# A change to a kernel

A Trainium2 kernel in Tile. Each change is traced through the code before it is run; then its result is given, and at the end why.

## The inputs

From the reference program:

~~~python
D_MODEL = 1024
BATCH = 1
SEQ = 1024
DEPTH = 1
D_MIX = 1024
POOL_WINDOWS = (2, 4, 8, 16)
POOL_WIDTH = 512
POOL_GROUP = POOL_WIDTH // len(POOL_WINDOWS)
N_HEADS = 8
N_KV_HEADS = 2
HEAD_DIM = 64
ATTN_WIDTH = N_HEADS * HEAD_DIM
KV_WIDTH = N_KV_HEADS * HEAD_DIM
N_IDX_HEADS = 8
IDX_DIM = 64
TOPK_MAX = 256
ROPE_THETA = 10000.0
Q_BLOCK = 128
EPS = 1e-6
SPLITS = (POOL_WIDTH, POOL_WIDTH, ATTN_WIDTH, KV_WIDTH, KV_WIDTH, ATTN_WIDTH,
          N_IDX_HEADS * IDX_DIM, IDX_DIM, N_IDX_HEADS)
D_IN_PROJ = 2888
kernel_name = "hybrid_pool_dsa_parallel_heads"
_drawn_inputs = setup_inputs
def setup_inputs(seed: int = 0) -> dict:
    key = jax.random.key(seed)
    ks = jax.random.split(key, 12)
    f32 = jnp.float32
    x = jax.random.normal(ks[0], (BATCH, SEQ, D_MODEL), f32)
    c = jax.random.normal(ks[1], (BATCH, D_MODEL), f32)
    norm_w = 1.0 + 0.1 * jax.random.normal(ks[2], (DEPTH, D_MODEL), f32)
    w_ada = jax.random.normal(ks[3], (DEPTH, D_MODEL, 3 * D_MODEL), f32) * D_MODEL ** -0.5
    b_ada = 0.01 * jax.random.normal(ks[4], (DEPTH, 3 * D_MODEL), f32)
    w_in = jax.random.normal(ks[5], (DEPTH, D_MODEL, D_IN_PROJ), f32) * D_MODEL ** -0.5
    q_norm_w = 1.0 + 0.1 * jax.random.normal(ks[6], (DEPTH, HEAD_DIM), f32)
    k_norm_w = 1.0 + 0.1 * jax.random.normal(ks[7], (DEPTH, HEAD_DIM), f32)
    w_pool = jax.random.normal(ks[8], (DEPTH, len(POOL_WINDOWS), POOL_GROUP, POOL_GROUP), f32) * POOL_GROUP ** -0.5
    pool_scale = 1.0 + 0.1 * jax.random.normal(ks[9], (DEPTH, POOL_WIDTH), f32)
    w_out = jax.random.normal(ks[10], (DEPTH, D_MIX, D_MODEL), f32) * D_MIX ** -0.5
    return {"x": x, "c": c, "norm_w": norm_w, "w_ada": w_ada, "b_ada": b_ada,
            "w_in": w_in, "q_norm_w": q_norm_w, "k_norm_w": k_norm_w,
            "w_pool": w_pool, "pool_scale": pool_scale, "w_out": w_out}
def setup_inputs(seed=0):
    import zlib
    import numpy as np
    out = dict(_drawn_inputs(seed))
    spreads = {}
    factors = {'b_ada': 5.547, 'q_norm_w': 8.0, 'k_norm_w': 8.0}
    for name, (base, spread) in spreads.items():
        noise = np.random.default_rng([zlib.crc32(name.encode()), seed]).standard_normal(out[name].shape)
        drawn = base * np.exp(spread * noise) if base else spread * noise
        out[name] = __import__('jax').numpy.asarray(drawn.astype(out[name].dtype))
    for name, factor in factors.items():
        out[name] = (out[name] * factor).astype(out[name].dtype)
    return out
~~~

## The kernel

This version passes the check below.

~~~python
from contextlib import ExitStack
import concourse.bass as bass
import concourse.tile as tile
from concourse import mybir
from concourse._compat import with_exitstack
F32 = mybir.dt.float32
F32R = mybir.dt.float32r
BF16 = mybir.dt.bfloat16
U16 = mybir.dt.uint16
I32 = mybir.dt.int32
AF = mybir.ActivationFunctionType
OP = mybir.AluOpType
AX = mybir.AxisListType
PSUM = bass.MemoryType.PSUM
P = 128
S = 1024
NT = 8
NH = 8
TOPK = 256
EPS = 1e-6
NEG = -3.0e38
MASK_NEG = -1.0e30
KVW = 328
NBIG = 35
WBUF = 4
KEYS = 33 * P
WORDER = [0, 9, 10, 11, 12, 13, 14, 15, 16, 1, 2, 3, 4, 5, 6, 7, 8]
SEL_RATE = 1.2
PV_LAG = 2
LEAD_S = 2
LEAD_E = 1
KEY_RATE = 0.6
FILL_RATE = 0.75
SWAP16 = [(i + 16) % 32 for i in range(32)]
@with_exitstack
def hybrid_layer(ctx, tc, xT, cT, nwT, badaT, wada, wq3, wet, wkv, qnw, knw, wpool,
                 pscale, wout, cosT, sinT, cosS, sinS, wcnt, ident_in, rowk, outT):
    nc = tc.nc
    V, A, G, PE = nc.vector, nc.scalar, nc.gpsimd, nc.tensor
    ctx.enter_context(tc.manual_schedule())
    cp = ctx.enter_context(tc.tile_pool(name="const", bufs=1))
    sp = ctx.enter_context(tc.tile_pool(name="small", bufs=2))
    rp = ctx.enter_context(tc.tile_pool(name="ring", bufs=2))
    bp = ctx.enter_context(tc.tile_pool(name="big", bufs=NBIG))
    dp = ctx.enter_context(tc.tile_pool(name="spill", bufs=1, space=bass.MemoryType.DRAM))
    p1 = ctx.enter_context(tc.tile_pool(name="ps1", bufs=4, space=PSUM))
    p2 = ctx.enter_context(tc.tile_pool(name="ps2", bufs=2, space=PSUM))
    cnt = [0]
    def nm(s):
        cnt[0] += 1
        return f"{s}_{cnt[0]}"
    def big(dt=F32, w=1024, s="b"):
        return bp.tile([P, w], dt, tag="b", name=nm(s))
    def ring(tag, shape, dt, bufs, pool=None):
        return (pool or rp).tile(shape, dt, tag=tag, name=nm(tag), bufs=bufs)
    def load(src, w=1024):
        t = ring("ld", [P, w], F32, 2)
        nc.sync.dma_start(t, src)
        return t
    def stage(w=512, parts=P):
        return ring("st", [parts, w], F32, 3)
    def small(s, w, dt=F32, bufs=2):
        return sp.tile([P, w], dt, tag=s, name=nm(s), bufs=bufs)
    def bank(w=512):
        return p1.tile([P, w], F32, tag="m", name=nm("m"))
    def pair():
        return p2.tile([P, 1024], F32, tag="s", name=nm("s"))
    def const(shape, dt, src=None, s="c"):
        t = cp.tile(shape, dt, name=nm(s))
        if src is not None:
            nc.sync.dma_start(t, src)
        return t
    def mm(out, lhsT, rhs, start, stop):
        PE.matmul(out, lhsT, rhs, start=start, stop=stop)
    def split_pool(src, hi, lo):
        G.tensor_scalar(hi, src, 1.0, 1.0, op0=OP.mult, op1=OP.mult)
        G.tensor_tensor(lo, src, hi.bitcast(F32), op=OP.subtract)
    def split_act(src, hi, lo):
        A.copy(hi, src)
        V.tensor_tensor(lo, src, hi.bitcast(F32), op=OP.subtract)
    class Streams:
        def __init__(self):
            self.items = []
        def add(self, gen, rate=1.0):
            self.items.append([gen, rate, 0.0])
        def tick(self):
            for it in list(self.items):
                it[2] += it[1]
                while it[2] >= 1.0:
                    it[2] -= 1.0
                    if next(it[0], self) is self:
                        self.items.remove(it)
                        break
        def drain(self):
            while self.items:
                for it in self.items:
                    it[2] = 1.0 - it[1]
                self.tick()
    side = Streams()
    def run(main):
        for _ in main:
            settle()
            side.tick()
    late = []
    def settle():
        while late:
            late.pop(0)()
    def seq(*gens):
        for g in gens:
            yield from g
    def once(fn, *args):
        fn(*args)
        yield
    c_sb = const([P, 8], F32, cT)
    xt = []
    for j in range(NT):
        t = big(s="xt")
        nc.sync.dma_start(t, xT[j])
        xt.append(t)
        if j == 0:
            ident = const([P, P], F32, ident_in)
    nw_sb = const([P, 8], F32, nwT)
    bada_sb = const([P, 24], F32, badaT)
    ones = const([P, 1], F32)
    G.memset(ones, 1.0)
    eps_sb = const([P, 1], F32)
    G.memset(eps_sb, EPS)
    blk = const([P, 2], F32)
    G.memset(blk, 0.0)
    G.memset(blk[0:64, 0:1], 1.0)
    G.memset(blk[64:128, 1:2], 1.0)
    masks = {}
    for i in range(2):
        n = (i + 1) * P
        m = cp.tile([P, n], BF16, name=nm("mask"))
        G.memset(m, 0.0)
        G.affine_select(m[:, i * P:n], m[:, i * P:n], pattern=[[-1, P]], base=0, channel_multiplier=1,
                        compare_op=OP.is_ge, fill=MASK_NEG)
        masks[i] = m
    keys = const([P, KEYS], U16)
    def key(i):
        o = sum((q + 1) * P for q in range(2, i))
        return keys[:, o:o + (i + 1) * P]
    mod_sb = const([P, 24], F32)
    gs = const([P, 8], F32)
    scb = big(s="scb")
    rsb = big(s="rsb")
    def modulation(w, col):
        m = mod_sb[:, col:col + 1]
        V.scalar_tensor_tensor(w, w, 1.0, scb, op0=OP.mult, op1=OP.mult, accum_out=m)
        V.tensor_tensor(m, m, bada_sb[:, col:col + 1], op=OP.add)
    hhi, hlo = [], []
    whl, ada, q3 = {}, {}, {}
    def lead_loads(j):
        ada[j] = []
        for q in range(2):
            t = big(s="wa")
            nc.sync.dma_start(t, wada[2 * j + q])
            ada[j].append(t)
        if j % 2 == 0:
            q3[j // 2] = load(wq3[j // 2], 768)
    def lead_split(j):
        w = q3[j // 2][:, j % 2 * 384:(j % 2 + 1) * 384]
        whl[j] = (ring("wh", [P, 384], F32R, WBUF), ring("wl", [P, 384], F32R, WBUF))
        split_pool(w, *whl[j])
    def lead_mod(j):
        modulation(ada[j][0], 8 + j)
        V.scalar_tensor_tensor(gs[:, j:j + 1], mod_sb[:, 8 + j:9 + j], 1.0, nw_sb[:, j:j + 1],
                               op0=OP.add, op1=OP.mult)
        modulation(ada[j][1], j)
    def lead_hi(j, ps=None):
        xn = big(s="xn")
        hhi.append(big(F32R, s="hhi"))
        for c in ([slice(0, 512), slice(512, 1024)] if j == 0 else [slice(0, 1024)]):
            if ps is not None:
                V.tensor_tensor(xn[:, c], xt[j][:, c], ps[:, c], op=OP.mult)
            else:
                G.tensor_tensor(xn[:, c], xt[j][:, c], rsb[:, c], op=OP.mult)
            A.activation(xn[:, c], xn[:, c], AF.Identity, scale=gs[:, j:j + 1], bias=mod_sb[:, j:j + 1])
            A.copy(hhi[j][:, c], xn[:, c])
        return xn
    def lead_lo(j, xn):
        hlo.append(big(F32R, s="hlo"))
        V.tensor_tensor(hlo[j], xn, hhi[j].bitcast(F32), op=OP.subtract)
    acc3 = [pair(), pair()]
    acc3c = [bank(), bank()]
    def qcol(e, half):
        if e < 2:
            return acc3[e][:, half * 512:(half + 1) * 512]
        return acc3c[half]
    sc = const([P, 8], F32)
    A.activation(sc, c_sb, AF.Silu)
    warm = const([P, 1], F32)
    A.activation(warm, eps_sb, AF.Sqrt)
    ps_c = [bank(), bank()]
    for b in range(NT):
        PE.transpose(ps_c[b // 4][:, b % 4 * P:(b % 4 + 1) * P], sc[:, b:b + 1].to_broadcast([P, P]), ident)
    for b in range(2):
        V.tensor_copy(scb[:, b * 512:(b + 1) * 512], ps_c[b])
    acc = None
    for j in range(NT):
        sq = big(s="sq")
        A.activation(sq, xt[j], AF.Square)
        if acc is not None:
            V.tensor_tensor(acc, acc, sq, op=OP.add)
        else:
            acc = sq
    for j in range(3):
        lead_loads(j)
    lead_split(0)
    ps_r = bank(8)
    for b in range(NT):
        mm(ps_r[:, b:b + 1], acc[:, b * P:(b + 1) * P], ones, True, True)
    rs = const([P, 8], F32)
    lead_mod(0)
    A.activation(rs, ps_r, AF.Sqrt, scale=1.0 / 1024.0, bias=eps_sb)
    V.reciprocal(rs, rs)
    ps_b = pair()
    for b in range(NT):
        PE.transpose(ps_b[:, b * P:(b + 1) * P], rs[:, b:b + 1].to_broadcast([P, P]), ident)
    xn = lead_hi(0, ps_b)
    A.copy(rsb, ps_b)
    lead_split(1)
    lead_mod(1)
    wk, wkq = [], []
    def load_wk(t):
        n = len(range(3 * t, min(3 * t + 3, NT))) * KVW
        wkq.append((load(wkv[:, 3 * t * KVW:3 * t * KVW + n], n), n))
    def split_wk(t):
        w, n = wkq[t]
        hi, lo = big(F32R, n, "wkh"), big(F32R, n, "wkl")
        split_act(w, hi, lo)
        for q in range(n // KVW):
            wk.append((hi[:, q * KVW:(q + 1) * KVW], lo[:, q * KVW:(q + 1) * KVW]))
    for j in range(NT):
        nxt = None
        lead_lo(j, xn)
        if j + 1 < NT:
            nxt = lead_hi(j + 1)
        if j + 2 < NT:
            lead_split(j + 2)
            lead_mod(j + 2)
        if j + 3 < NT:
            lead_loads(j + 3)
        if 4 <= j < 7:
            load_wk(j - 4)
        if j >= 5:
            split_wk(j - 5)
        whi, wlo = whl[j]
        steps = [(whi, hhi[j], k, h) for k in range(1) for h in range(2)]
        order = [(k, h) for k in range(3) for h in range(2)]
        if j == 0:
            order = [(0, 0), (1, 0), (0, 1), (1, 1), (2, 0), (2, 1)]
        for k, half in order:
            wt, ht = ((whi, hhi[j]), (wlo, hhi[j]), (whi, hlo[j]))[k]
            for e in range(3):
                mm(qcol(e, half), wt[:, e * P:(e + 1) * P], ht[:, half * 512:(half + 1) * 512],
                   j == 0 and k == 0, j == NT - 1 and k == 2)
        xn = nxt
    tabs = {}
    for n, src in (("cos", cosT), ("sin", sinT)):
        tabs[n] = big(s=n)
        nc.sync.dma_start(tabs[n], src)
    cosS_sb = const([P, 8, 64], F32, cosS)
    sinS_sb = const([P, 8, 64], F32, sinS)
    rowk_sb = const([P, 18], F32, rowk)
    qnw_sb = const([P, 1], F32, qnw)
    knw_sb = const([P, 64], F32, knw)
    psc_sb = const([P, 4], F32, pscale)
    wcnt_sb = const([P, 4, 16], F32, wcnt)
    wp_sb = const([P, 4, P], F32, wpool)
    wt_load, wt_split = {}, {}
    def need_load(n):
        if n < 17 and n not in wt_load:
            wt_load[n] = load(wet[WORDER[n]])
    def need_split(c):
        n, kh = c // 2, c % 2
        if n < 17 and c not in wt_split:
            need_load(n)
            wt_split[c] = (ring("wh", [P, 512], F32R, WBUF), ring("wl", [P, 512], F32R, WBUF))
            split_pool(wt_load[n][:, kh * 512:(kh + 1) * 512], *wt_split[c])
    def etile(n, out_cb):
        ps = [bank(), bank()]
        for kh in range(2):
            need_split(2 * n + kh)
            need_split(2 * n + kh + 1)
            need_load(n + 1)
            for half in range(2):
                if half == 1:
                    need_split(2 * n + kh + 2)
                for jj in range(4):
                    j = 4 * kh + jj
                    whi, wlo = wt_split[2 * n + kh]
                    for k, (wt, ht) in enumerate(((whi, hhi[j]), (wlo, hhi[j]), (whi, hlo[j]))):
                        mm(ps[half], wt[:, jj * P:(jj + 1) * P], ht[:, half * 512:(half + 1) * 512],
                           j == 0 and k == 0, j == NT - 1 and k == 2)
                if kh == 1:
                    late.append(lambda half=half: out_cb(half, ps[half]))
                yield
    def rotate(x, n0):
        xs = x[:, n0:]
        n = S - n0
        cos_sb, sin_sb = tabs["cos"][:, n0:], tabs["sin"][:, n0:]
        sw = big(w=n, s="sw")
        V.stream_shuffle(sw, xs, SWAP16)
        yield
        G.tensor_tensor(xs, xs, cos_sb, op=OP.mult)
        G.tensor_tensor(sw, sw, sin_sb, op=OP.mult)
        yield
        V.tensor_tensor(xs, xs, sw, op=OP.add)
    def stack(x, ta, tb):
        A.copy(ta[0:64], x[0:64])
        A.copy(tb[64:128], x[64:128])
        V.tensor_tensor(ta[64:128], x[0:64], ta[0:64].bitcast(F32), op=OP.subtract)
        V.tensor_tensor(tb[0:64], x[64:128], tb[64:128].bitcast(F32), op=OP.subtract)
    def rope_rows(src, out):
        t2 = stage().rearrange("p (s d) -> p s d", s=8)
        s5 = src.rearrange("p s (a h i) -> p s a h i", a=2, h=2)
        t5 = t2.rearrange("p s (a h i) -> p s a h i", a=2, h=2)
        c5 = sinS_sb.rearrange("p s (a h i) -> p s a h i", a=2, h=2)
        for h in range(2):
            for aa in range(2):
                V.tensor_tensor(t5[:, :, aa, h, :], s5[:, :, aa, 1 - h, :], c5[:, :, aa, h, :], op=OP.mult)
        V.tensor_tensor(src, src, cosS_sb, op=OP.mult)
        for d in range(2):
            V.tensor_tensor(out[:, :, d, :], src, t2, op=OP.add)
    def dup_transpose(rows, hi, lo):
        ps = pair()
        for st in range(NT):
            PE.transpose(ps[:, st * P:(st + 1) * P], rows[:, st, :], ident)
        yield
        split_act(ps, hi, lo)
    vrow = big(s="vrow")
    krow = big(s="krow")
    kirow = stage()
    wi = const([P, 8, 8], F32)
    def key_value_rows():
        for st in range(NT):
            ps = bank(KVW)
            for j in range(NT):
                hi, lo = wk[j]
                for k, (ht, wt) in enumerate(((hhi[j], hi), (hlo[j], hi), (hhi[j], lo))):
                    mm(ps, ht[:, st * P:(st + 1) * P], wt, j == 0 and k == 0, j == NT - 1 and k == 2)
            def cb(st=st, ps=ps):
                A.copy(krow[:, st * P:(st + 1) * P], ps[:, 0:128])
                A.copy(vrow[:, st * P:(st + 1) * P], ps[:, 128:256])
                A.copy(kirow[:, st * 64:(st + 1) * 64], ps[:, 256:320])
                A.mul(wi[:, st, :], ps[:, 320:328], 0.125 * 8 ** -0.5)
            late.append(cb)
            if st >= 5:
                need_load(0)
            if st == 6:
                need_split(0)
            yield
    qi = []
    def index_queries(x):
        yield from rotate(x, 256)
        yield
        ta, tb = big(F32R, S - 256, "qi"), big(F32R, S - 256, "qi")
        stack(x[:, 256:], ta, tb)
        qi.extend((ta, tb))
        yield
    qi_x = []
    for e in range(3):
        x = big(s="qix")
        if e < 2:
            A.copy(x, acc3[e])
        else:
            for half in range(2):
                A.copy(x[:, half * 512:(half + 1) * 512], qcol(e, half))
        qi_x.append(x)
    def gate_mods():
        for b in range(NT):
            modulation(load(wada[16 + b]), 16 + b)
            yield
    side.add(seq(*[index_queries(x) for x in qi_x]), 1.4)
    side.add(gate_mods(), 1.0)
    run(key_value_rows())
    settle()
    x3 = big(s="qix")
    ki_hi, ki_lo = big(F32R, s="kih"), big(F32R, s="kil")
    kid = ring("kt", [P, S], F32, 2).rearrange("p (s t d) -> p s t d", s=8, t=2)
    side.add(once(rope_rows, kirow.rearrange("p (s d) -> p s d", s=8), kid))
    run(etile(0, lambda half, ps: A.copy(x3[:, half * 512:(half + 1) * 512], ps)))
    side.drain()
    side.add(seq(dup_transpose(kid.rearrange("p s t d -> p s (t d)"), ki_hi, ki_lo), index_queries(x3)))
    ga_d = dp.tile([P, 4, S], F32, name="ga_d")
    mixp_d = dp.tile([P, 4, S], F32, name="mixp_d")
    def gates(e):
        def cb(half, ps):
            t = stage()
            A.activation(t, ps, AF.Silu)
            late.append(lambda: nc.sync.dma_start(ga_d[:, e, half * 512:(half + 1) * 512], t))
        return etile(1 + e, cb)
    run(gates(0))
    side.drain()
    score = {}
    s23 = big(w=896, s="score")
    score[2], score[3] = s23[:, 0:384], s23[:, 384:896]
    for i in range(4, NT):
        score[i] = big(w=(i + 1) * P, s="score")
    def index_scores():
        for i in (7, 6, 5, 4, 3, 2):
            n = (i + 1) * P
            for h in range(NH):
                ps = pair()
                qh = qi[h][:, i * P - 256:(i + 1) * P - 256]
                for c0 in range(0, n, 512):
                    c1 = min(n, c0 + 512)
                    mm(ps[:, c0:c1], qh, ki_hi[:, c0:c1], True, False)
                    mm(ps[:, c0:c1], qh, ki_lo[:, c0:c1], False, True)
                r = ring("kt", [P, S], F32, 2)
                A.activation(r[:, :n], ps[:, :n], AF.Relu)
                if h == 0:
                    V.tensor_scalar(score[i], r[:, :n], wi[:, i, 0:1], None, op0=OP.mult)
                else:
                    V.scalar_tensor_tensor(score[i], r[:, :n], wi[:, i, h:h + 1], score[i],
                                           op0=OP.mult, op1=OP.add)
                yield
            d = score[i][:, i * P:n]
            G.affine_select(d, d, pattern=[[-1, P]], base=0, channel_multiplier=1,
                            compare_op=OP.is_ge, fill=NEG)
    side.add(seq(gates(1), gates(2)), 1.0 / 6)
    run(index_scores())
    side.drain()
    tiles = list(range(2, NT))
    on_act = (6, 7)
    nt = len(tiles)
    def selection():
        W = [(i + 1) * P for i in tiles]
        c0, neg, sgn, kc = (small(s, nt, bufs=1) for s in ("c0", "neg", "sgn", "kc"))
        for q, i in enumerate(tiles):
            A.activation(ring("junk", [P, W[q]], BF16, 2), score[i], AF.Sign,
                         accum_out=c0[:, q:q + 1])
        yield
        V.tensor_tensor(neg, c0, rowk_sb[:, 0:nt], op=OP.is_lt)
        V.tensor_scalar(sgn, neg, -2.0, 1.0, op0=OP.mult, op1=OP.add)
        V.tensor_tensor(kc, neg, rowk_sb[:, nt:2 * nt], op=OP.mult)
        V.tensor_tensor(kc, kc, rowk_sb[:, 2 * nt:3 * nt], op=OP.add)
        def magnitude(q, i):
            m = ring("kt", [P, W[q]], F32, 2)
            A.activation(m, score[i], AF.Relu, scale=sgn[:, q:q + 1])
            return m.bitcast(U16)
        for q, i in enumerate(tiles):
            m = magnitude(q, i)
            V.tensor_copy(key(i), m[:, 1::2])
            yield
        def bisect(nbits, out):
            a0 = tiles.index(on_act[0])
            x = small("x", nt)
            V.memset(x[:, 0:a0], float(1 << (nbits - 1)))
            V.memset(x[:, a0:nt], float(1 << (nbits - 1)) - 0.5)
            for b in range(nbits - 1, -1, -1):
                c = small("c", nt)
                for q, i in enumerate(tiles):
                    if i in on_act:
                        A.activation(ring("ajunk", [P, W[q]], BF16, 1), key(i), AF.Sign,
                                     bias=x[:, q:q + 1], scale=-1.0, accum_out=c[:, q:q + 1])
                    else:
                        V.tensor_scalar(ring("junk", [P, W[q]], BF16, 2), key(i), x[:, q:q + 1], None,
                                        op0=OP.is_lt, op1=OP.add, accum_out=c[:, q:q + 1])
                yield
                a, y = small("a", nt), small("y", nt)
                if b:
                    V.tensor_scalar(y, x, -float(1 << (b - 1)), None, op0=OP.add)
                    x = small("x", nt)
                else:
                    V.tensor_scalar(y[:, 0:a0], x[:, 0:a0], -1.0, None, op0=OP.add)
                    V.tensor_scalar(y[:, a0:nt], x[:, a0:nt], -0.5, None, op0=OP.add)
                    x = out
                V.tensor_tensor(a, c, kc, op=OP.is_le)
                V.scalar_tensor_tensor(x, a, float(1 << b), y, op0=OP.mult, op1=OP.add)
        th, tl = small("th", nt, bufs=1), small("tl", nt, bufs=1)
        yield from bisect(15, th)
        for q, i in enumerate(tiles):
            m = magnitude(q, i)
            w, k2 = ring("selw", [P, W[q]], U16, 2), ring("selw", [P, W[q]], U16, 2)
            V.tensor_scalar(w, key(i), th[:, q:q + 1], 65535.0, op0=OP.is_gt, op1=OP.mult)
            V.scalar_tensor_tensor(k2, key(i), th[:, q:q + 1], m[:, 0::2], op0=OP.is_equal, op1=OP.mult)
            V.tensor_tensor(key(i), k2, w, op=OP.max)
            yield
        yield from bisect(16, tl)
        ti, tj = small("ti", nt, I32, 1), small("tj", nt, I32, 1)
        V.tensor_copy(ti, th)
        V.tensor_copy(tj, tl)
        V.tensor_scalar(ti, ti, 16, None, op0=OP.logical_shift_left)
        V.tensor_tensor(ti, ti, tj, op=OP.bitwise_or)
        nth = small("nth", nt, bufs=1)
        V.scalar_tensor_tensor(nth, ti.bitcast(F32), -1.0, sgn, op0=OP.mult, op1=OP.mult)
        sg = {}
        cg = small("cg", nt, bufs=1)
        def signs(q, i):
            sg[i] = ring("junk", [P, W[q]], BF16, 2)
            A.activation(sg[i], score[i], AF.Sign, bias=nth[:, q:q + 1], scale=1.0, accum_out=cg[:, q:q + 1])
        signs(0, tiles[0])
        for q, i in enumerate(tiles):
            if q + 1 < nt:
                signs(q + 1, tiles[q + 1])
            eq, cum = ring("selw", [P, W[q]], BF16, 2), ring("selw", [P, W[q]], U16, 2)
            V.tensor_scalar(eq, sg[i], 0.0, None, op0=OP.is_equal)
            V.tensor_tensor_scan(cum, eq, eq, 0.0, op0=OP.add, op1=OP.max)
            need = small("need", 1)
            V.tensor_scalar(need, cum[:, W[q] - 1:W[q]], cg[:, q:q + 1], 0.5, op0=OP.subtract, op1=OP.mult)
            V.tensor_scalar(need, need, float(TOPK - W[q] // 2), None, op0=OP.add)
            mk = key(i).bitcast(BF16)
            V.scalar_tensor_tensor(eq, cum, need, sg[i], op0=OP.is_le, op1=OP.add)
            V.tensor_scalar(mk, eq, 1.0, MASK_NEG, op0=OP.is_lt, op1=OP.mult)
            masks[i] = mk
            yield
    kT = []
    def attention_keys():
        ksq = big(s="ksq")
        kss = const([P, 16], F32)
        A.activation(ksq, krow, AF.Square)
        V.tensor_reduce(kss, ksq.rearrange("p (a d) -> p a d", d=64), axis=AX.X, op=OP.add)
        yield
        A.activation(kss, kss, AF.Sqrt, scale=1.0 / 64.0, bias=eps_sb)
        V.reciprocal(kss, kss)
        kn = krow.rearrange("p (a d) -> p a d", d=64)
        V.tensor_tensor(kn, kn, kss.unsqueeze(2).to_broadcast([P, 16, 64]), op=OP.mult)
        yield
        V.tensor_tensor(kn, kn, knw_sb.unsqueeze(1).to_broadcast([P, 16, 64]), op=OP.mult)
        yield
        k4 = krow.rearrange("p (s g d) -> p s g d", s=8, g=2)
        for g in range(2):
            kd = big(s="kd").rearrange("p (s t d) -> p s t d", s=8, t=2)
            rope_rows(k4[:, :, g, :], kd)
            yield
            yield
            kT.append((big(F32R, s="kh"), big(F32R, s="kl")))
            yield from dup_transpose(kd.rearrange("p s t d -> p s (t d)"), *kT[g])
            yield
    rsq = const([P, 8, 8], F32)
    q_d = dp.tile([P, 4, S], F32, name="q_d")
    def queries(e):
        sq, x = big(s="qsq"), big(s="qr")
        def after():
            pq = pair()
            for st in range(NT):
                mm(pq[:, st * 2:st * 2 + 2], sq[:, st * P:(st + 1) * P], blk, True, True)
            yield
            r = rsq[:, :, 2 * e:2 * e + 2]
            A.activation(r, pq[:, 0:16].rearrange("p (s h) -> p s h", h=2), AF.Sqrt, scale=1.0 / 64.0, bias=eps_sb)
            yield
            V.reciprocal(r, r)
            V.tensor_scalar(r, r, 0.125, None, op0=OP.mult)
            yield from rotate(x, 0)
            yield
            nc.sync.dma_start(q_d[:, e, :], x)
        def cb(half, ps):
            c = slice(half * 512, (half + 1) * 512)
            A.activation(sq[:, c], ps, AF.Square)
            A.activation(x[:, c], ps, AF.Copy, scale=qnw_sb)
            if half == 1:
                side.add(after(), 0.7)
        return etile(5 + e, cb)
    def pool_mixer(g):
        u, gp = big(s="u"), big(s="gp")
        def mix():
            cur = u
            win = 1
            for lv in range(g + 1):
                nx = big(s="nx")
                G.tensor_tensor(nx[:, win:], cur[:, win:], cur[:, 0:S - win], op=OP.add)
                G.tensor_copy(nx[:, 0:win], cur[:, 0:win])
                cur = nx
                win *= 2
                yield
            V.tensor_tensor(cur[:, 0:16], cur[:, 0:16], wcnt_sb[:, g, :], op=OP.mult)
            V.scalar_tensor_tensor(u, cur, 1.0 / win, u, op0=OP.mult, op1=OP.subtract)
            yield
            yield
            ps = pair()
            for half in range(2):
                c = slice(half * 512, (half + 1) * 512)
                mm(ps[:, c], wp_sb[:, g, :], u[:, c], True, True)
            yield
            for half in range(2):
                c = slice(half * 512, (half + 1) * 512)
                t = stage()
                V.scalar_tensor_tensor(t, ps[:, c], psc_sb[:, g:g + 1], gp[:, c], op0=OP.mult, op1=OP.mult)
                late.append(lambda c=c, t=t: nc.sync.dma_start(mixp_d[:, g, c], t))
            yield
        def cb_u(half, ps):
            A.copy(u[:, half * 512:(half + 1) * 512], ps)
        def cb_g(half, ps):
            A.activation(gp[:, half * 512:(half + 1) * 512], ps, AF.Silu)
            if half == 1:
                side.add(mix(), 1.0)
        yield from etile(9 + 2 * g, cb_u)
        yield from etile(10 + 2 * g, cb_g)
    vv = []
    def attention_values():
        for t in range(2):
            vv.append(big(F32R, s="vv"))
            v4 = vv[t].rearrange("p (a t d) -> p a t d", a=8, t=2)
            pv = vrow[:, t * 512:(t + 1) * 512].rearrange("p (a d) -> p a d", d=64)
            split_act(pv, v4[:, :, 0, :], v4[:, :, 1, :])
            yield
    side.add(selection(), SEL_RATE)
    side.add(attention_keys(), KEY_RATE)
    run(gates(3))
    for e in range(4):
        run(queries(e))
    side.add(attention_values(), 0.2)
    for g in range(4):
        run(pool_mixer(g))
    settle()
    mixa = {}
    qs, gates_in = {}, {}
    def queries_of(i):
        x = ring("kt", [P, 4, P], F32, 2)
        nc.sync.dma_start(x, q_d[:, :, i * P:(i + 1) * P])
        yield
        qq = big(F32R, s="qq").rearrange("p (e t s) -> p e t s", e=4, t=2)
        stack(x, qq[:, :, 0, :], qq[:, :, 1, :])
        qs[i] = qq
    def scores_of(i, g):
        n = (i + 1) * P
        qq = qs[i]
        mx, nb = small("mx", 4, bufs=4), small("nb", 4, bufs=4)
        per = min(4, 1024 // n)
        ex = []
        for q in range(4):
            ps = pair()
            qh = qq[:, 2 * g + q // 2, q % 2, :]
            for c0 in range(0, n, 512):
                c1 = min(n, c0 + 512)
                mm(ps[:, c0:c1], qh, kT[g][0][:, c0:c1], True, False)
                mm(ps[:, c0:c1], qh, kT[g][1][:, c0:c1], False, True)
            if q % per == 0:
                slot = big(w=per * n, s="ex")
            e = slot[:, (q % per) * n:(q % per + 1) * n]
            V.tensor_tensor_reduce(e, ps[:, :n], masks[i], scale=1.0, scalar=NEG,
                                   op0=OP.add, op1=OP.max, accum_out=mx[:, q:q + 1])
            ex.append(e)
            yield
        V.scalar_tensor_tensor(nb, mx, -1.0, rsq[:, i, 4 * g:4 * g + 4], op0=OP.mult, op1=OP.mult)
        qs[i, g] = (ex, nb)
    def softmax_of(i, g):
        ex, nb = qs[i, g]
        if g == 0:
            gates_in[i] = big(w=512, s="gt").rearrange("p (e s) -> p e s", e=4)
            nc.sync.dma_start(gates_in[i], ga_d[:, :, i * P:(i + 1) * P])
        sm, ri = small("sume", 4, bufs=4), small("ri", 4, bufs=4)
        for q in range(4):
            h = 4 * g + q
            A.activation(ex[q], ex[q], AF.Exp, bias=nb[:, q:q + 1], scale=rsq[:, i, h:h + 1],
                         accum_out=sm[:, q:q + 1])
            V.reciprocal(ri[:, q:q + 1], sm[:, q:q + 1])
            G.tensor_scalar(ex[q], ex[q], ri[:, q:q + 1], 1.0, op0=OP.mult, op1=OP.mult)
            yield
    def values_of(i, g):
        c = i // 4
        ex = qs[i, g][0]
        gt = gates_in[i]
        if (c, g) not in mixa:
            mixa[c, g] = (big(F32R, s="mah"), big(F32R, s="mal"))
        mh, ml = (t.rearrange("p (e s) -> p e s", e=2) for t in mixa[c, g])
        ot = bank()
        pws = []
        def pv(kb):
            vt = vv[kb // 4][:, (kb % 4) * 256 + g * P:(kb % 4) * 256 + (g + 1) * P]
            mm(ot, vt, pws[kb][:, 0, :], kb == 0, False)
            mm(ot, vt, pws[kb][:, 1, :], False, kb == i)
        for kb in range(i + 1):
            pt = bank()
            for q in range(4):
                PE.transpose(pt[:, q * P:(q + 1) * P], ex[q][:, kb * P:(kb + 1) * P], ident)
            pw = big(F32R, s="pw").rearrange("p (t n) -> p t n", t=2)
            pws.append(pw)
            split_act(pt, pw[:, 0, :], pw[:, 1, :])
            if kb >= PV_LAG:
                pv(kb - PV_LAG)
            yield
        for kb in range(max(0, i + 1 - PV_LAG), i + 1):
            pv(kb)
        yield
        ob = stage(parts=64)
        om = stage(256)
        A.copy(ob, ot[64:128, :])
        V.tensor_tensor(ob, ot[0:64, :], ob, op=OP.add)
        o4 = ob.rearrange("p (e t s) -> p e t s", e=2, t=2)
        om3 = om.rearrange("p (e s) -> p e s", e=2)
        for t in range(2):
            V.tensor_copy(om3[t * 64:(t + 1) * 64], o4[:, :, t, :])
        G.tensor_tensor(om3, om3, gt[:, 2 * g:2 * g + 2, :], op=OP.mult)
        yield
        s0 = (i % 4) * P
        V.tensor_copy(mh[:, :, s0:s0 + P], om3)
        V.tensor_tensor(ml[:, :, s0:s0 + P], om3, mh[:, :, s0:s0 + P].bitcast(F32), op=OP.subtract)
    wo = {}
    def wo_load(n):
        if n < 16 and n not in wo:
            wo[n] = load(wout[n % 8])
    wo_s = {}
    def wo_split(c):
        n, kh = c // 2, c % 2
        if n < 16 and c not in wo_s:
            wo_load(n)
            wo_s[c] = (ring("wh", [P, 512], F32R, WBUF), ring("wl", [P, 512], F32R, WBUF))
            split_pool(wo[n][:, kh * 512:(kh + 1) * 512], *wo_s[c])
    def project(c):
        cs = slice(c * 512, (c + 1) * 512)
        mph, mpl = [], []
        for g in range(4):
            hl = big(F32R, s="mp")
            t = stage()
            nc.sync.dma_start(t, mixp_d[:, g, cs])
            split_pool(t, hl[:, 0:512], hl[:, 512:1024])
            mph.append(hl[:, 0:512])
            mpl.append(hl[:, 512:1024])
            yield
        for g in range(2):
            for e in range(2):
                mph.append(mixa[c, g][0][:, e * 512:(e + 1) * 512])
                mpl.append(mixa[c, g][1][:, e * 512:(e + 1) * 512])
        for dt in range(NT):
            n = 8 * c + dt
            xo = stage()
            nc.sync.dma_start(xo, xT[dt, :, cs])
            ps = bank()
            for kh in range(2):
                wo_split(2 * n + kh)
                wo_load(n + 1)
                wo_split(2 * n + kh + 1)
                whi, wlo = wo_s[2 * n + kh]
                for kk in range(4):
                    k = 4 * kh + kk
                    for q, (wt, mt) in enumerate(((whi, mph), (wlo, mph), (whi, mpl))):
                        mm(ps, wt[:, kk * P:(kk + 1) * P], mt[k], k == 0 and q == 0, k == NT - 1 and q == 2)
                    if kk % 2:
                        yield
            V.scalar_tensor_tensor(xo, ps, mod_sb[:, 16 + dt:17 + dt], xo, op0=OP.mult, op1=OP.add)
            nc.sync.dma_start(outT[dt, :, cs], xo)
    def interleave(*gens):
        gens = [g for g in gens if g is not None]
        while gens:
            for g in list(gens):
                if next(g, gens) is gens:
                    gens.remove(g)
            yield
    units = [(i, g) for i in range(NT) for g in range(2)]
    nu = len(units)
    def stage_of(fn, u, first=False):
        if 0 <= u < nu and not (first and u % 2):
            return fn(units[u][0]) if first else fn(*units[u])
    for u in range(-LEAD_S - 1, nu):
        if u == 8:
            side.add(project(0), FILL_RATE)
        if u + LEAD_S >= 0 and u + LEAD_S < nu and units[u + LEAD_S][0] not in masks:
            side.drain()
        run(interleave(stage_of(values_of, u), stage_of(scores_of, u + LEAD_S), stage_of(softmax_of, u + LEAD_E),
                       stage_of(queries_of, u + LEAD_S + 1, True)))
    side.drain()
    run(project(1))
def _tables():
    import numpy as np
    half = 32
    e = -(np.arange(half, dtype=np.float32) / np.float32(half))
    freqs = (10000.0 ** e.astype(np.float64)).astype(np.float32)
    ang = np.arange(S, dtype=np.float32)[:, None] * freqs[None, :]
    cos = np.cos(ang.astype(np.float64)).astype(np.float32)
    sin = np.sin(ang.astype(np.float64)).astype(np.float32)
    ch = np.arange(64)
    f = (ch // 32) * 16 + ch % 16
    sign = np.where((ch % 32) < 16, -1.0, 1.0).astype(np.float32)
    cs = cos[:, f]
    sn = sin[:, f] * sign
    cosT = np.tile(cs.T, (2, 1))
    sinT = np.tile(sn.T, (2, 1))
    cosS = cs.reshape(8, P, 64).transpose(1, 0, 2)
    sinS = sn.reshape(8, P, 64).transpose(1, 0, 2)
    t = np.arange(16)
    wc = np.stack([w / np.minimum(t + 1, w) for w in (2, 4, 8, 16)]).astype(np.float32)
    wcnt = np.broadcast_to(wc[None], (P, 4, 16))
    w = np.arange(3, 9) * P
    f = np.where(w > 6 * P, 2, 1)
    rowk = np.concatenate([2 * TOPK - w, -f * (w - 255 - TOPK), w - f * TOPK])
    rowk = np.broadcast_to(rowk.astype(np.float32)[None], (P, 18))
    return dict(cosT=cosT, sinT=sinT, cosS=cosS, sinS=sinS, wcnt=wcnt,
                ident=np.eye(P, dtype=np.float32), rowk=rowk.astype(np.float32))
def _arrays(x, c, norm_w, w_ada, b_ada, w_in, q_norm_w, k_norm_w, w_pool, pool_scale, w_out):
    import numpy as np
    x, c, norm_w, w_ada, b_ada, w_in, q_norm_w, k_norm_w, w_pool, pool_scale, w_out = (
        np.asarray(a)[0] for a in (x, c, norm_w, w_ada, b_ada, w_in, q_norm_w, k_norm_w,
                                   w_pool, pool_scale, w_out))
    ch = np.arange(64)
    perm = (ch % 32 // 16) * 32 + (ch // 32) * 16 + ch % 16
    tb = _tables()
    a = {}
    a["xT"] = x.T.reshape(8, P, S)
    a["cT"] = c.reshape(8, P).T
    a["nwT"] = norm_w.reshape(8, P).T
    a["badaT"] = b_ada.reshape(24, P).T
    wt = w_ada.T.reshape(24, P, 1024)
    order = [b for j in range(8) for b in (8 + j, j)] + list(range(16, 24))
    a["wada"] = wt[order]
    sp = np.cumsum((512, 512, 512, 128, 128, 512, 512, 64, 8))
    u, gp, q, k, v, ga, qi, ki, wi = np.split(w_in, sp[:-1], axis=1)
    def heads(w):
        return w.reshape(1024, -1, 64)[:, :, perm].reshape(1024, -1)
    q, k, qi, ki = heads(q), heads(k), heads(qi), heads(ki)
    a["wq3"] = qi[:, :384].reshape(4, 2, P, 384).transpose(0, 2, 1, 3).reshape(4, P, 768)
    def et(w, e):
        return w[:, e * P:(e + 1) * P].reshape(8, P, P).transpose(1, 0, 2).reshape(P, 1024)
    tiles = [et(qi, 3)]
    for g in range(4):
        tiles += [et(u, g), et(gp, g)]
    tiles += [et(ga, e) for e in range(4)] + [et(q, e) for e in range(4)]
    a["wet"] = np.stack(tiles)
    kv = np.concatenate([k, v, ki, wi], axis=1)
    a["wkv"] = kv.reshape(8, P, KVW).transpose(1, 0, 2).reshape(P, 8 * KVW)
    a["qnw"] = np.tile(q_norm_w[perm], 2)[:, None]
    a["knw"] = np.broadcast_to(k_norm_w[perm][None], (P, 64))
    a["wpool"] = w_pool.transpose(1, 0, 2)
    a["pscale"] = pool_scale.reshape(4, P).T
    a["wout"] = np.stack([et(w_out, d) for d in range(8)])
    for n in ("cosT", "sinT", "cosS", "sinS", "wcnt", "ident", "rowk"):
        a[n] = tb[n]
    return {n: np.ascontiguousarray(t) for n, t in a.items()}
def kernel(**inputs):
    import numpy as np
    import concourse.bacc as bacc
    from concourse.bass_utils import run_bass_kernel_spmd
    arrays = _arrays(**inputs)
    nc = bacc.Bacc("TRN2", target_bir_lowering=False, num_devices=1)
    args = [nc.dram_tensor(n, t.shape, mybir.dt.from_np(t.dtype), kind="ExternalInput").ap()
            for n, t in arrays.items()]
    args.append(nc.dram_tensor("outT", (8, P, S), F32, kind="ExternalOutput").ap())
    with tile.TileContext(nc) as tc:
        hybrid_layer(tc, *args)
    r = run_bass_kernel_spmd(nc, [arrays], core_ids=[0])
    return np.ascontiguousarray(r.results[0]["outT"].reshape(1024, S).T).reshape(1, S, 1024)
~~~

## The check

Each version is built for the chip and then run in the instruction-level simulator with its race detector on. The run must end, and the outputs must be finite and agree with the reference within bounds. A version can fail by a data race, a semaphore race, a deadlock, NaN or inf, wrong values, a read of memory that it has not written, or a refusal by the build. The simulator fills memory that was never written with NaN and refuses most reads of bytes that still belong to an earlier tile. Tile gives a tile its slot at its first write; tiles of one tag take their slots in the order in which the code first writes them, while other ready work may be reordered; a deadlock over slots is found when the kernel is built. The race detector takes semaphore waits and drains, with what follows from them, as order. Queue order serves between TensorE's matmuls and transposes, except in the row-tile case below; on another engine it does not order a compute instruction's write after an earlier compute instruction's read, whatever the distance. It also counts as data races, when nothing orders them, two engines on one PSUM bank and 32-partition quadrant, reads included; two matmuls from different row tiles of one tiling mode into one bank and quadrant; and two Pool instructions in which different Q7 cores both read or both write the same 16 partitions, the cores being counted from each operand's start partition. A wait on an engine's compute instruction covers its earlier compute instructions. Most reads of SBUF or PSUM bytes last written under another tensor's name are refused, padding included.

## Change 1, to the kernel above

~~~diff
--- before.py
+++ after.py
@@ -25,12 +25,13 @@
 WBUF = 4
 KEYS = 33 * P
 WORDER = [0, 9, 10, 11, 12, 13, 14, 15, 16, 1, 2, 3, 4, 5, 6, 7, 8]
-SEL_RATE = 1.2
+SEL_RATE = 0.85
 PV_LAG = 2
 LEAD_S = 2
 LEAD_E = 1
 KEY_RATE = 0.6
-FILL_RATE = 0.75
+POOLED_RATE = 0.7
+ATTENDED_RATE = 0.25
 SWAP16 = [(i + 16) % 32 for i in range(32)]
 @with_exitstack
 def hybrid_layer(ctx, tc, xT, cT, nwT, badaT, wada, wq3, wet, wkv, qnw, knw, wpool,
@@ -279,7 +280,7 @@
             need_load(n)
             wt_split[c] = (ring("wh", [P, 512], F32R, WBUF), ring("wl", [P, 512], F32R, WBUF))
             split_pool(wt_load[n][:, kh * 512:(kh + 1) * 512], *wt_split[c])
-    def etile(n, out_cb):
+    def etile(n, out_cb, grain=4):
         ps = [bank(), bank()]
         for kh in range(2):
             need_split(2 * n + kh)
@@ -294,9 +295,10 @@
                     for k, (wt, ht) in enumerate(((whi, hhi[j]), (wlo, hhi[j]), (whi, hlo[j]))):
                         mm(ps[half], wt[:, jj * P:(jj + 1) * P], ht[:, half * 512:(half + 1) * 512],
                            j == 0 and k == 0, j == NT - 1 and k == 2)
-                if kh == 1:
-                    late.append(lambda half=half: out_cb(half, ps[half]))
-                yield
+                    if (jj + 1) % grain == 0:
+                        if kh == 1 and jj == 3:
+                            late.append(lambda half=half: out_cb(half, ps[half]))
+                        yield
     def rotate(x, n0):
         xs = x[:, n0:]
         n = S - n0
@@ -386,12 +388,12 @@
     side.add(seq(dup_transpose(kid.rearrange("p s t d -> p s (t d)"), ki_hi, ki_lo), index_queries(x3)))
     ga_d = dp.tile([P, 4, S], F32, name="ga_d")
     mixp_d = dp.tile([P, 4, S], F32, name="mixp_d")
-    def gates(e):
+    def gates(e, grain=4):
         def cb(half, ps):
             t = stage()
             A.activation(t, ps, AF.Silu)
             late.append(lambda: nc.sync.dma_start(ga_d[:, e, half * 512:(half + 1) * 512], t))
-        return etile(1 + e, cb)
+        return etile(1 + e, cb, grain)
     run(gates(0))
     side.drain()
     score = {}
@@ -420,7 +422,7 @@
             d = score[i][:, i * P:n]
             G.affine_select(d, d, pattern=[[-1, P]], base=0, channel_multiplier=1,
                             compare_op=OP.is_ge, fill=NEG)
-    side.add(seq(gates(1), gates(2)), 1.0 / 6)
+    side.add(seq(gates(1, 1), gates(2, 1)), 2.0 / 3)
     run(index_scores())
     side.drain()
     tiles = list(range(2, NT))
@@ -689,50 +691,63 @@
         s0 = (i % 4) * P
         V.tensor_copy(mh[:, :, s0:s0 + P], om3)
         V.tensor_tensor(ml[:, :, s0:s0 + P], om3, mh[:, :, s0:s0 + P].bitcast(F32), op=OP.subtract)
-    wo = {}
-    def wo_load(n):
-        if n < 16 and n not in wo:
-            wo[n] = load(wout[n % 8])
-    wo_s = {}
-    def wo_split(c):
-        n, kh = c // 2, c % 2
-        if n < 16 and c not in wo_s:
-            wo_load(n)
-            wo_s[c] = (ring("wh", [P, 512], F32R, WBUF), ring("wl", [P, 512], F32R, WBUF))
-            split_pool(wo[n][:, kh * 512:(kh + 1) * 512], *wo_s[c])
-    def project(c):
+    y_d = dp.tile([P, NT, S], F32, name="y_d")
+    mph, mpl = [], []
+    wchunks = [(0, dt) for dt in range(NT)] + [(1, dt) for _ in range(2) for dt in range(NT)]
+    wo, wo_s = {}, {}
+    def wo_load(q):
+        if q < len(wchunks) and q not in wo:
+            kh, dt = wchunks[q]
+            wo[q] = load(wout[dt][:, kh * 512:(kh + 1) * 512], 512)
+    def wo_split(q):
+        if q < len(wchunks) and q not in wo_s:
+            wo_load(q)
+            wo_s[q] = (ring("wh", [P, 512], F32R, WBUF), ring("wl", [P, 512], F32R, WBUF))
+            split_pool(wo[q], *wo_s[q])
+    def mixed_loads():
+        for g in range(4):
+            hi, lo, t = big(F32R, s="mph"), big(F32R, s="mpl"), load(mixp_d[:, g, :])
+            yield
+            split_pool(t, hi, lo)
+            mph.append(hi)
+            mpl.append(lo)
+            yield
+    def accumulate(ps, q, hi, lo, fine=2):
+        whi, wlo = wo_s[q]
+        for k in range(4):
+            for t, (wt, mt) in enumerate(((whi, hi), (wlo, hi), (whi, lo))):
+                mm(ps, wt[:, k * P:(k + 1) * P], mt[k], k == 0 and t == 0, k == 3 and t == 2)
+            if (k + 1) % fine == 0:
+                yield
+    def finish(ps, xo, dt, out):
+        V.scalar_tensor_tensor(xo, ps, mod_sb[:, 16 + dt:17 + dt], xo, op0=OP.mult, op1=OP.add)
+        nc.sync.dma_start(out, xo)
+    def project_pooled():
+        for dt in range(NT):
+            for q in range(dt, dt + 3):
+                wo_split(q)
+            wo_load(dt + 3)
+            for c in range(2):
+                cs = slice(c * 512, (c + 1) * 512)
+                xo = stage()
+                nc.sync.dma_start(xo, xT[dt, :, cs])
+                ps = bank()
+                yield from accumulate(ps, dt, [m[:, cs] for m in mph], [m[:, cs] for m in mpl])
+                late.append(lambda ps=ps, xo=xo, dt=dt, cs=cs: finish(ps, xo, dt, y_d[:, dt, cs]))
+    def project_attended(c):
         cs = slice(c * 512, (c + 1) * 512)
-        mph, mpl = [], []
-        for g in range(4):
-            hl = big(F32R, s="mp")
-            t = stage()
-            nc.sync.dma_start(t, mixp_d[:, g, cs])
-            split_pool(t, hl[:, 0:512], hl[:, 512:1024])
-            mph.append(hl[:, 0:512])
-            mpl.append(hl[:, 512:1024])
-            yield
-        for g in range(2):
-            for e in range(2):
-                mph.append(mixa[c, g][0][:, e * 512:(e + 1) * 512])
-                mpl.append(mixa[c, g][1][:, e * 512:(e + 1) * 512])
+        hi = [mixa[c, g][0][:, e * 512:(e + 1) * 512] for g in range(2) for e in range(2)]
+        lo = [mixa[c, g][1][:, e * 512:(e + 1) * 512] for g in range(2) for e in range(2)]
         for dt in range(NT):
-            n = 8 * c + dt
+            q0 = 8 + 8 * c + dt
+            for q in range(q0, q0 + 3):
+                wo_split(q)
+            wo_load(q0 + 3)
             xo = stage()
-            nc.sync.dma_start(xo, xT[dt, :, cs])
+            nc.sync.dma_start(xo, y_d[:, dt, cs])
             ps = bank()
-            for kh in range(2):
-                wo_split(2 * n + kh)
-                wo_load(n + 1)
-                wo_split(2 * n + kh + 1)
-                whi, wlo = wo_s[2 * n + kh]
-                for kk in range(4):
-                    k = 4 * kh + kk
-                    for q, (wt, mt) in enumerate(((whi, mph), (wlo, mph), (whi, mpl))):
-                        mm(ps, wt[:, kk * P:(kk + 1) * P], mt[k], k == 0 and q == 0, k == NT - 1 and q == 2)
-                    if kk % 2:
-                        yield
-            V.scalar_tensor_tensor(xo, ps, mod_sb[:, 16 + dt:17 + dt], xo, op0=OP.mult, op1=OP.add)
-            nc.sync.dma_start(outT[dt, :, cs], xo)
+            yield from accumulate(ps, q0, hi, lo)
+            late.append(lambda ps=ps, xo=xo, dt=dt, cs=cs: finish(ps, xo, dt, outT[dt, :, cs]))
     def interleave(*gens):
         gens = [g for g in gens if g is not None]
         while gens:
@@ -745,15 +760,18 @@
     def stage_of(fn, u, first=False):
         if 0 <= u < nu and not (first and u % 2):
             return fn(units[u][0]) if first else fn(*units[u])
+    side.add(seq(mixed_loads(), project_pooled()), POOLED_RATE)
     for u in range(-LEAD_S - 1, nu):
         if u == 8:
-            side.add(project(0), FILL_RATE)
+            side.drain()
+            side.add(project_attended(0), ATTENDED_RATE)
         if u + LEAD_S >= 0 and u + LEAD_S < nu and units[u + LEAD_S][0] not in masks:
             side.drain()
         run(interleave(stage_of(values_of, u), stage_of(scores_of, u + LEAD_S), stage_of(softmax_of, u + LEAD_E),
                        stage_of(queries_of, u + LEAD_S + 1, True)))
     side.drain()
-    run(project(1))
+    run(project_attended(1))
+    settle()
 def _tables():
     import numpy as np
     half = 32
~~~

### Trace

1. The hunks in order.
   - Constants: `SEL_RATE` goes from 1.2 to 0.85. `FILL_RATE` is replaced by 0.7 (pooled) and 0.25 (attended).
   - `etile`: a `grain` argument, with the yield moved inside the `jj` loop. It touches tag `m` banks and rings `wh`/`wl`.
   - `gates`: passes `grain` on. `gates(1, 1)` and `gates(2, 1)` run at rate 2/3.
   - Projection: split into `mixed_loads` (8 `big` tiles, tag `ld`), `project_pooled` (tags `st`, `m`, `wh`/`wl`, new DRAM tile `y_d`) and `project_attended`. `finish` goes through `late`.
   - Driver: the pooled work is added before u = -3, a drain comes at u == 8, and a final `settle()` is added.

2. `etile` with grain 4: `(jj + 1) % 4 == 0` holds only at jj = 3, which is the old yield point. With grain 1 there are 16 yields per tile, 32 for both. `index_scores` gives 6*8 = 48 ticks, and 48 * 2/3 = 32 nexts. If rounding leaves the last one to `side.drain()`, one callback waits in `late` until the first round of `gates(3)`. That round writes one new bank out of four, so nothing blocks.

3. `selection` at 0.85. Yields are 1 + 6 + 15 + 6 + 16 = 44 before the mask loop, then 6 more. Ticks before the attention loop are 4 (`gates(3)`) + 16 (`queries`) + 32 (`pool_mixer`) = 52, so 44 nexts. The seven left take about 8 more ticks. `masks[2]` is first wanted at u = 2, which is 22 ticks into the loop. Hence `not in masks` never triggers a drain there, and the pooled generator is not drained early.

4. Does `mixed_loads` read `mixp_d[:, 3, :]` before it is written? `mix()` for g = 3 takes its first next in the last round of `pool_mixer(3)`. Its eighth next, after the second `late.append`, falls at loop tick 7, and the DMAs go out in the settle before tick 8. At rate 0.7 the seventh next of `mixed_loads` (load of g = 3) comes at about tick 10. The write precedes the read in code and Tile tracks the DRAM tile. Closed by `late.append(lambda c=c, t=t: nc.sync.dma_start(mixp_d[:, g, c], t))`.

5. Weight chunks. `wchunks` has 24 entries: 0-7 with kh 0, 8-15 and 16-23 with kh 1. `q0 = 8 + 8 * c + dt` gives 8-15 and 16-23. Ring `wh` holds q, q+1 and q+2 of four. Ring `ld` holds one unread chunk of two. `wout[dt][:, 512:1024]` holds the attention rows, matching the order of `hi` in `project_attended`. The sum xT + gate*pooled + gate*attended equals the old value.

6. Ticks of the attention loop. A generator with y yields costs y + 1 rounds. u = -3: `queries_of` alone, 2. u = -2: `scores_of`, 5 (cumulative 7). u = -1: 5 (12). u = 0: max(4, 5) = 5 (17). u = 1: 5 (22). Then 5, 5, 6, 6, 7, 7, giving 58 before u = 8. 58 * 0.7 = 40.6, so 40 nexts; the generator has 8 + 16*2 = 40 yields. The drain at u == 8 makes only the last append, so many unfinished banks do not pile up there.

7. Tag `m` banks. In one main round the live ones can be a pooled bank whose `finish` is still in `late`, the next pooled bank, `ot` and `pt`. That is 4 of `bufs=4`, which fits.

8. Tag `st`: `return ring("st", [parts, w], F32, 3)` gives three slots. Users in the loop include `xo` in the pooled projection, and `ob = stage(parts=64)` with `om = stage(256)` in `values_of`. The old `project` finished its `xo` inline, so one `xo` plus `ob` plus `om` made 3. Now `late.append(lambda ps=ps, xo=xo, ...: finish(...))` leaves the old `xo` unfinished, and the same next goes on to `xo = stage()` and its DMA. Can `ob` and `om` be written while two `xo` tiles are live?

9. Nexts by number: 1-8 are `mixed_loads`; 9 starts pooled tile 0; 10 is its second yield; 11 appends tile 0's finish and starts tile 1; 13 appends tile 1's finish and starts tile 2. Odd nexts from 11 to 39 leave two `xo` tiles live until the following settle. `run` takes the main round before `settle()`, so a whole main round lies between.

10. The round that writes `ob` and `om` is round i + 3 of a unit.
    - u = 0, i = 0: round 3, preceded by tick 12 + 2 = 14. floor(9.8) = 9 and floor(9.1) = 9 at tick 13; one `xo` is live. 1 + 2 = 3 fits.
    - u = 1, i = 0: round 3, preceded by tick 17 + 2 = 19. floor(0.7*19 = 13.3) = 13, and at tick 18 floor(12.6) = 12. So next 13 ran at tick 19: `xo` of tile 1 waits in `late`, `xo` of tile 2 has been loaded.
    - `A.copy(ob, ot[64:128, :])` takes the third slot. `V.tensor_copy(om3[...], o4[...])` needs a fourth, while `ob` is still its source.
    - A middle trip, u = 4: preceded by tick 36, 25.2 against 24.5, next 25, again odd. The last, u = 7: tick 56, 39.2 against 38.5, next 39, odd too.
    No rounding margin is involved in these.

11. What could free a slot for `om`? `xo` of tile 1 is freed by `finish`, a VectorE instruction followed by a DMA, both in the settle after this round. `xo` of tile 2 is finished later still. `ob` is freed by the very copies that write `om`. The kernel runs under `tc.manual_schedule()`, so VectorE takes its instructions in written order: the `om` copy stands before `finish` and waits for a slot that only `finish` can release. The Trainium skill describes VectorE's queue as strict FIFO, so the chip would not move `finish` ahead either. Only a scheduler that hoisted `finish` would escape, and nothing printed shows that under the manual schedule.

12. Tag `b` remains: the pooled work keeps 8 more tiles live up to u = 8, beside 4 `kT`, 2 `vv`, `mixa`, `ex`, `pw`, `qq` and `gt`. Around u = 6 the sum is near 34 of 35. That is tight, but it is met later than u = 1 and would be the same kind of failure.

13. Weighing: order of DRAM traffic, weight indices, banks and values hold. The `st` ring is asked for four live tiles out of three at u = 1, by fixed counts and on every run. The forecast is a slot deadlock found by the build, with the `om` write waiting on the deferred `finish`.

Verdict before the run: it deadlocks (chance of passing: 7 in 100).

### Result

The version deadlocked.

~~~text
DeadlockException: Deadlock detected!
Tile st_909_3573 (needed by I-3576, InstTensorCopy from kernel.py::688) is waiting for a slot of tag 'st' of pool 'ring' (bufs=3); all of that tag's slots are held by st_886_3498, st_906_3563, st_908_3572.
If the tiles on a line above must be live at the same time, raise bufs= for their tag or give some of them another tag.
  line 849, in kernel: with tile.TileContext(nc) as tc:
~~~

## Trying a fix

Steps 8 to 11 found this: by their count, st_909_3573 is `om`, wanted by the copy I-3576, while st_886_3498 and st_906_3563 are the two `xo` and st_908_3572 is `ob`, filling `bufs=3`. The deferred `finish` in `project_pooled` is at fault; `project_attended` repeats it.

~~~diff
--- before.py
+++ after.py
@@ -734,5 +734,5 @@
                 ps = bank()
                 yield from accumulate(ps, dt, [m[:, cs] for m in mph], [m[:, cs] for m in mpl])
-                late.append(lambda ps=ps, xo=xo, dt=dt, cs=cs: finish(ps, xo, dt, y_d[:, dt, cs]))
+                finish(ps, xo, dt, y_d[:, dt, cs])
     def project_attended(c):
         cs = slice(c * 512, (c + 1) * 512)
@@ -748,5 +748,5 @@
             ps = bank()
             yield from accumulate(ps, q0, hi, lo)
-            late.append(lambda ps=ps, xo=xo, dt=dt, cs=cs: finish(ps, xo, dt, outT[dt, :, cs]))
+            finish(ps, xo, dt, outT[dt, :, cs])
     def interleave(*gens):
         gens = [g for g in gens if g is not None]
~~~

Each `finish` now precedes the next `xo = stage()`, so one `xo` with `ob` and `om` makes three. The last yield of `accumulate` still separates matmuls and evacuation. No SBUF is added, and a bank is released sooner. The u == 8 drain still writes all of `y_d` before its reads. The main risk is tag `b`: counting slots from first writes, u = 7 comes near 34 of 35. A pass is likely. Chance of passing: 88 in 100.

The patched version passed the check.

The pass confirms that finishing each `xo` before `stage()` takes the next removes the slot deadlock, and it bears out the tag `b` forecast only as far as "it fits", not the count of 34. The patched version was not run on a chip. The patch cures the fault for the check and gives up only the deferral of `finish` through `late`. The hunk in `project_attended` was not tested alone.

## Why change 1 failed

The message gives the first half of the rule: a tile that has no slot yet cannot be written while all `bufs` slots of its tag are held. The second half is read from `tc.manual_schedule()` and agrees with the deadlock: a release traced behind the waiting write on the same engine cannot come first. Before the change, `project` evacuated its `xo` inline before taking another, so `ob` and `om` always had the two remaining `st` slots.

On a chip. The build stops while the instructions are being ordered, so no program exists and nothing reaches a chip.

The trace in hindsight. The forecast was right. Steps 8 to 11 decided it and hold: four live `st` tiles, `next` 13 at tick 19, and `finish` behind the `om` copy. The tick sums (7, 12, 17, 22, 58), the odd nexts 25 and 39, and the 44 selection yields all recount.

Step 12's "near 34 of 35" was given without a tally. The patched version leaves that tag's demand as it was and builds, so the second suspicion, a slot deadlock in tag `b`, does not come true. Its pass also supports the closings on `mixp_d`, the weight chunks and the banks, though for the banks with each pooled one released earlier than in step 7.

To carry over. When the last use of a ring tile is deferred to a later callback while the generator already takes its next tile, count the tag's live tiles in the main round between the two, including every other user of that tag, against `bufs`.
